# A change to a kernel

A Trainium2 kernel in raw Bass. Each change is traced through the code before it is run; then its result is given, and at the end why.

## The inputs

From the reference program:

~~~python
D_MODEL = 1024
BATCH = 1
SEQ = 256
DEPTH = 1
D_MIX = 512
N_BRANCH = 3
GLA_HEADS = 4
GLA_DK = 64
GLA_DV = 128
GLA_RANK = 16
GLA_TAU = 16.0
GLA_CHUNK = 64
POOL_WINDOWS = (2, 4, 8, 16)
POOL_GROUPS = 4
POOL_GC = D_MIX // POOL_GROUPS
MOBA_HEADS = 8
MOBA_DH = D_MIX // MOBA_HEADS
MOBA_BLOCK = 256
MOBA_TOPK = 3
MOBA_QBLOCK = 128
D_FF = -(-8 * D_MODEL // (3 * 256)) * 256
EPS = 1e-6
NEG = -1e30
IN_SIZES = (GLA_HEADS * GLA_DK, GLA_HEADS * GLA_DK, GLA_HEADS * GLA_DV, GLA_RANK,
            GLA_HEADS * GLA_DV, D_MIX, D_MIX, D_MIX, D_MIX, N_BRANCH * D_MODEL)
D_IN = sum(IN_SIZES)
D_FF_2 = 2816
HEAD_DIM = 64
NSA_HEADS = 8
NSA_KV_GROUPS = 2
NSA_HPG = NSA_HEADS // NSA_KV_GROUPS
CMP_BLOCK = 32
CMP_STRIDE = 16
CMP_HIDDEN = 256
SEL_BLOCK = 64
SEL_TOP_N = 16
SEL_Q_BLOCK = 64
WINDOW = 512
WIN_Q_BLOCK = 128
FOX_HEADS = 8
FOX_Q_BLOCK = 128
MEM_LEN = 256
MEM_HEADS = 4
MEM_HEAD_DIM = D_MODEL // MEM_HEADS
NUM_BUCKETS = 32
MAX_DISTANCE = 128
RMS_EPS = 1e-6
def setup_inputs(seed=0):
    out = dict(first_inputs(seed))
    for name, value in second_inputs(seed + 1).items():
        if name != "x":
            out[name + "_2"] = value
    return out
def setup_inputs(seed=0):
    import zlib
    import numpy as np
    out = dict(_drawn_inputs(seed))
    spreads = {}
    factors = {'gla_b_g': 2.933,
     'ffn1_norm_2': 8.0,
     'mix_norm_2': 8.0,
     'cmp_pos_k_2': 8.0,
     'cmp_pos_v_2': 3.42,
     'mem_q_norm_2': 8.0,
     'mem_kv_norm_2': 8.0,
     'ffn2_norm_2': 23.991,
     'final_norm_2': 8.378}
    for name, (base, spread) in spreads.items():
        noise = np.random.default_rng([zlib.crc32(name.encode()), seed]).standard_normal(out[name].shape)
        drawn = base * np.exp(spread * noise) if base else spread * noise
        out[name] = __import__('jax').numpy.asarray(drawn.astype(out[name].dtype))
    for name, factor in factors.items():
        out[name] = (out[name] * factor).astype(out[name].dtype)
    return out
~~~

## The kernel

This version passes the check below. Parts that the changes do not touch are left out, as marked.

~~~python
# ... lines 1 to 3 stand in the diff
from concourse import mybir
F32 = mybir.dt.float32
F32R = mybir.dt.float32r
U8 = mybir.dt.uint8
ALU = mybir.AluOpType
ACT = mybir.ActivationFunctionType
AX = mybir.AxisListType.X
NEG = -1e30
EPS = 1e-6
T = 256
D = 1024
# ... lines 15 to 17 left out
NSPL = 4
AHEAD = 2
START, ROOM = 16512, 212832
def _cols(*spans):
    return np.concatenate([np.arange(a, b) for a, b in spans])
def weight_chunks():
    out = []
    def add(name, weight, cols, rows):
        out.append((name, weight, cols, rows))
    def halves(name, weight, rows):
        for n in range(2):
            add(f"{name}{n}", weight, _cols((512 * n, 512 * n + 512)), rows)
    def ffn(name, gate, up, down):
        for c in range(11):
            add(f"{name}gu{c}", (gate, up), _cols((256 * c, 256 * c + 256)), D)
        halves(f"{name}dn", down, FF)
    add("qk", "w_in", _cols((256, 512), (0, 256)), D)
    for name, a, b in (("g1", 1024, 1040), ("gv", 512, 1024), ("gr", 1040, 1552),
                       ("pu", 1552, 2064), ("mq", 2064, 2576), ("mk", 2576, 3088), ("mv", 3088, 3600)):
# ... lines 37 to 45 stand in the diff
    w = "mix_w_in_2"
    add("qf", w, _cols((1304, 1816)), D)
    add("kf", w, _cols((1816, 2328)), D)
    add("vf", w, _cols((2328, 2840)), D)
    add("gf", w, _cols((2840, 2848), (1280, 1304)), D)
    add("kv", w, _cols((512, 576), (512, 576), (576, 640), (576, 640),
                       (640, 704), (640, 704), (704, 768), (704, 768)), D)
    add("qn", w, _cols(*[(64 * (4 * g + i), 64 * (4 * g + i) + 64) for i in range(4) for g in range(2)]), D)
# ... lines 54 to 57 left out
    for n in range(4):
        add(f"mkv{n}", "mem_w_kv_2", _cols((512 * n, 512 * n + 512)), D)
    halves("up1", "w_up_fox_2", 512)
    halves("up0", "w_up_nsa_2", 512)
    halves("mo", "mix_w_out_2", D)
    halves("cq", "mem_w_q_2", D)
    halves("co", "mem_w_o_2", D)
# ... lines 65 to 81 stand in the diff
C_ALL = 577 + 256
def constants():
    f = np.float32
# ... lines 85 to 98 left out
    parts = []
# ... lines 100 to 112 left out
    sel = np.zeros((8, 8, 128), f)
    for h in range(8):
        sel[h, h] = -1
# ... lines 116 to 121 left out
class Signal:
    counting = True
    def __init__(self, sem):
        self.sem, self.n, self.value = sem, 0, {}
    def did(self, *key):
        self.n += 1
        if Signal.counting:
            self.value[key] = self.n
        assert self.value[key] == self.n, (self.sem.name, key)
        return self.sem, 1
    def at(self, *key):
        return self.sem, self.value.get(key, 0) if Signal.counting else self.value[key]
class Landing:
    def __init__(self, sem, times=1):
        self.sem, self.times = sem, times
    def at(self):
        return self.sem, 16 * self.times
class Line:
    def __init__(self, e):
        self.e, self.seen = e, {}
# ... lines 142 to 151 left out
class Banks:
    def __init__(self, tiles, full, out):
        self.tiles, self.sem_full, self.sem_out, self.where = tiles, full, out, {}
        self.restart()
    def restart(self):
        self.turn, self.uses = {"big": 0, "small": 0}, [0] * 8
    def take(self, ring, *key):
        first, n = (0, 4) if ring == "big" else (4, 4)
# ... lines 160 to 174 left out
    def out(self, *key):
        b, n = self.where.get(key, (4, 0))
        return self.sem_out[b], n
# ... lines 178 to 189 stand in the diff
            "vsw": ("a", "n3"), "mkv0": ("b", "n4"), "mkv1": ("b", "n4"), "mkv2": ("a", "n4"), "mkv3": ("a", "n4"),
            "cq0": ("b", "n5"), "cq1": ("b", "n5")}
for _n in range(6):
# ... lines 193 to 195 left out
for _n in range(2):
    for _name, _of in (("br0", "gla"), ("br1", "pool"), ("br2", "yc"), ("wo", "mixed"), ("up1", "ofox"), ("up0", "onsa"),
                       ("mo", "y"), ("co", "co"), ("f0dn", "f0"), ("f1dn", "f1"), ("f2dn", "f2")):
        PRODUCTS[f"{_name}{_n}"] = ("a", _of)
for _n in range(11):
# ... lines 201 to 216 stand in the diff
        while split[0] <= min(u, n_units - 1):
            yield "split", None, 0, split[0]
            split[0] += 1
    def tick():
        for name in list(left):
            yield "step", name, 0, 0
            left[name] -= 1
            if not left[name]:
                del left[name]
                if name in THEN:
                    spawn(THEN[name])
    def drain(*names):
        names = names or tuple(left)
        while any(n in left for n in names):
            yield from tick()
    def spawn(name):
        left[name] = STEPS[name]
    def do(name):
        yield "do", name, 0, 0
    def product(name, mid={}):
        for j, u in enumerate(chunks[name]):
            yield from split_to(u + AHEAD)
            if j in mid:
                yield from mid[j]()
            yield "unit", name, j, u
            yield from tick()
        yield "end", name, 0, 0
    def at_once(name):
        def mid():
            spawn(name)
            yield from tick()
        return mid
    def ffn(i, mid={}):
# ... lines 250 to 259 stand in the diff
    yield from split_to(0)
    yield from do("half0_1")
    yield from split_to(AHEAD)
    yield from do("squares0")
    spawn("rest0")
    for name in ("qk", "g1", "gv"):
        yield from product(name)
# ... lines 267 to 272 left out
    moba = False
    for n in range(6):
        yield from product(f"gt{n}")
        if not moba and "gla" not in left:
            spawn("moba")
            moba = True
    yield from drain()
    if not moba:
# ... lines 281 to 296 stand in the diff
    yield from do("row2")
    yield from product("f0dn0", {10: drain})
    yield from product("f0dn1")
    yield from do("rms1")
# ... lines 301 to 307 stand in the diff
    spawn("w1")
    yield from product("qf", {1: at_once("second3")})
    for name in ("kf", "vf", "gf"):
        yield from product(name)
    spawn("gf_tokens")
    yield from drain("memory")
    spawn("fox")
    yield from product("kv")
    spawn("cmp")
    for name in ("qn", "ksw", "vsw"):
        yield from product(name)
    for n in range(4):
        yield from product(f"gg{n}")
    yield from drain("fox")
# ... lines 322 to 342 stand in the diff
    spawn("end_first")
    yield from product("f2dn1")
    yield from drain()
    yield from do("end")
def build(nc, io):
    with ExitStack() as ctx:
# ... lines 349 to 352 left out
        class Region:
            def __init__(self, tag, off):
                self.tag, self.off = tag, off
# ... lines 356 to 364 left out
        hT_hi, hT_lo = fix.new("hT_hi", [128, 8, T], F32R), fix.new("hT_lo", [128, 8, T], F32R)
# ... lines 366 to 383 left out
        br_hi, br_lo = m1.new("br_hi", [128, 8, T], F32R), m1.new("br_lo", [128, 8, T], F32R)
# ... lines 385 to 406 left out
        mixed = m1.new("mixed", [128, 2, D], off=r1)
# ... lines 408 to 410 left out
        yc = m1.new("yc", [128, 2, 512], off=gqk_off)
# ... lines 412 to 428 left out
        sel = m2.new("sel", [128, 8, 128])
# ... lines 430 to 435 left out
        w1 = [m2.new(f"w1{i}", [128, 16, 256], off=w1_off + 16384 * i) for i in range(2)]
# ... lines 437 to 445 left out
        rel = m2.new("rel", [128, 8 * 384])
# ... lines 447 to 458 left out
        onsa, ofox = m2.new("onsa", [128, 2, 512]), m2.new("ofox", [128, 2, 512])
# ... lines 460 to 472 left out
        co = cm.new("co", [128, 2, D])
# ... lines 474 to 480 left out
        def col(name, i):
            return cols[:, COLS[name][0] + i:COLS[name][0] + i + 1]
# ... lines 483 to 491 left out
        def signal(name):
            signals.append(Signal(sem(name)))
            return signals[-1]
        w_hi, w_lo, used = signal("weights_upper"), signal("weights_lower"), signal("unit_multiplied")
        x_hi, x_new = signal("features_upper"), signal("x_updated")
# ... lines 497 to 512 left out
        land.update({f"w1{i}": Landing(sem(f"l_w1{i}"), 4) for i in range(2)})
        units, chunks, _ = unit_plan()
        plan = list(order(chunks, len(units)))
        ends = {name: chunks[name][-1] for name in chunks}
        class Norm:
            def __init__(self, i, dst, src):
                self.i, self.name, self.dst, self.src = i, NORMS[i], dst, src
                self.ss, self.s2, self.r = (stat[:, 8 * i + a:8 * i + b] for a, b in ((0, 4), (4, 6), (6, 8)))
                self.rT = rTs[i % 2]
            def wide(self, p=128, n=2):
                return self.rT[0:p, :].unsqueeze(1).to_broadcast([p, n, T])
        def on_bank(tag):
            return lambda k: ps.out("x", tag, k // 2)
        parts = {f"n{i}": Split(hT_hi, hT_lo, 0, on_bank(f"n{i}")) for i in range(7)}
        parts["n4"] = Split(u_hi, u_lo, 0, on_bank("n4"))
# ... lines 528 to 534 stand in the diff
        parts["co"] = Split(oT_hi, oT_lo, 0, on_bank("co"))
        for _i in range(3):
            parts[f"f{_i}"] = Split(hid_hi, hid_lo, 0, lambda k, i=_i: hid_l.at(i, k // 2))
        norms = [Norm(i, f"n{i}", memx if i == 4 else x) for i in range(7)]
        def norm_of(name):
            return norms[int(PRODUCTS[name][1][1])]
# ... lines 541 to 548 stand in the diff
                return [((0, lower), (1, upper))]
            return [((0, lower[:2]), (1, upper[:2])), ((2, lower[2:]), (3, upper[2:]))]
        def score_heads(name, n):
# ... lines 552 to 566 left out
        def run(line, unit=None, split=None, end=None, do=None, tasks=None):
# ... lines 568 to 587 left out
        def tensor(q):
            e = q.e
            ps.restart()
            def unit(name, j, u):
                kind, of = PRODUCTS[name]
                xs, ids = parts[of], chunks[name]
                _, kt, n, k0 = units[u]
                hi = whi[u % NSPL][:, 0:kt * n].rearrange("p (k n) -> p k n", n=n)
                lo = wlo[u % NSPL][:, 0:kt * n].rearrange("p (k n) -> p k n", n=n)
# ... lines 597 to 602 left out
                for k in range(kt):
                    q.wait_ge(*xs.ready(k0 + k))
                q.wait_ge(*w_lo.at(u))
                first, last = j == 0, j == len(ids) - 1
# ... lines 607 to 652 left out
            def rest(i):
                yield
                yield
                yield
                across(i)
            def gla():
# ... lines 659 to 774 left out
            def moba():
# ... lines 776 to 824 left out
            def fox():
# ... lines 826 to 935 left out
            def memory():
# ... lines 937 to 943 left out
            def gf_tokens():
                yield
                s = ps.take("small", "gf_tokens")
                q.wait_ge(*ps.empty("gf_tokens"))
# ... lines 948 to 950 left out
                r.then_inc(*ps.filled("gf_tokens"))
            def mem_heads(g):
# ... lines 953 to 984 left out
                yield
                for qb in range(2):
# ... lines 987 to 993 stand in the diff
            def second(i):
                for t in range(2):
                    q.wait_ge(*x_at(i, 1, t))
                half(i, 1)
                yield from rest(i)
            def begin_half(n):
                q.wait_ge(*land["ident"].at())
                for t in range(2):
                    q.wait_ge(*land[f"x{t}"].at())
                half(0, n)
            def mixed_half(n):
                for t in range(2):
                    q.wait_ge(*gated.at("m", 2, n, t))
                turned("mixed", 4 * n, 4, lambda t: mixed[:, t, 512 * n:512 * n + 512])
            def y_half(n):
# ... lines 1009 to 1020 stand in the diff
                turned("yc", 0, 4, lambda t: yc[:, t, :])
            def turn_ofox():
                for qb in range(2):
                    q.wait_ge(*ps.out("fox", "values", qb))
                turned("ofox", 0, 4, lambda t: ofox[:, t, :])
            def turn_onsa():
                for qb in range(2):
                    q.wait_ge(*nsa_v.at("added", "win", qb))
                turned("onsa", 0, 4, lambda t: onsa[:, t, :])
            def rms(i):
                for n in range(2):
                    for t in range(2):
# ... lines 1033 to 1047 stand in the diff
            def split(u):
                _, k, n, _ = units[u]
                q.wait_ge(s_raw[u % NRAW], 16 * (u // NRAW + 1))
                if u >= NSPL:
                    q.wait_ge(*used.at(u - NSPL))
                e.activation(whi[u % NSPL][:, 0:k * n], raw[u % NRAW][:, 0:k * n], ACT.Copy).then_inc(*w_hi.did(u))
# ... lines 1054 to 1067 stand in the diff
            def square(out, in_, accum, *key):
                if squared.n:
                    q.wait_ge(squared.sem, squared.n)
# ... lines 1071 to 1075 left out
            def rows_out(name, out):
                m = norm_of(name)
                for t in range(2):
# ... lines 1079 to 1081 left out
                    e.activation(o, ps.tile(name, t)[:, 0:o.shape[-1]], ACT.Identity,
                                 scale=m.r[:, t:t + 1]).then_inc(*ps.emptied(name, t))
            def sigmoids(name, out):
                m = norm_of(name)
                for t in range(2):
                    q.wait_ge(*used.at(ends[name]))
                    q.wait_ge(*root.at(m.i))
                    e.activation(out[:, t, :], ps.tile(name, t)[:, :], ACT.Sigmoid,
                                 scale=m.r[:, t:t + 1]).then_inc(*ps.emptied(name, t))
            def out_gr():
                for t in range(2):
                    q.wait_ge(*used.at(ends["gr"]))
                    q.wait_ge(*root.at(0))
                    e.activation(gr[:, t, :], ps.tile("gr", t)[:, :], ACT.Silu,
                                 scale=norms[0].r[:, t:t + 1]).then_inc(*ps.emptied("gr", t))
# ... lines 1097 to 1100 left out
                    square(junk[:, :], ps.tile(name, t)[:, :], ss[:, 2 * n + t:2 * n + t + 1], "rms", i, n, t)
# ... lines 1102 to 1105 left out
            def turn(i, c):
                yield
                q.wait_ge(*hid_v.at(i, c))
                e.activation(hid_hi[:, 2 * c:2 * c + 2, :], hh[c % 2][:, :, :], ACT.Copy).then_inc(*hid_h.did(i, c))
                yield
            def gla():
# ... lines 1112 to 1120 left out
                e.activation(lab[:, :, :], lab[:, :, :], ACT.Exp, scale=-1.0).then_inc(*gla_a.did("exp"))
# ... lines 1122 to 1125 left out
                for pr in range(2):
                    q.wait_ge(*gla_v.at("levels"))
                    e.activation(lE[:, :, pr, :], lE[:, :, pr, :], ACT.Exp, scale=1.0 / 16).then_inc(*gla_a.did("decay", pr))
                    if pr == 0:
                        yield
                for pr in range(2):
                    for _ in range(6):
                        yield
                    for h in range(2 * pr, 2 * pr + 2):
                        q.wait_ge(*ps.full("gla_cross", h))
                        q.wait_ge(*gla_v.at("cleared"))
                        e.activation(acc[:, 2, h, :], ps.tile("gla_cross", h)[:, 0:128],
                                     ACT.Copy).then_inc(*ps.emptied("gla_cross", h))
# ... lines 1139 to 1178 left out
            def moba():
# ... lines 1180 to 1182 left out
            def fox():
# ... lines 1184 to 1195 left out
            def together(name):
# ... lines 1197 to 1204 left out
                def copied(qb, b):
                    q.wait_ge(*ps.full(name, "turned", qb, b))
                    e.activation(PTs[qb][:, b:b + 4, :], ps.tile(name, "turned", qb, b)[:, :].rearrange("p (i t) -> p i t", i=4),
                                 ACT.Copy).then_inc(*ps.emptied(name, "turned", qb, b))
# ... lines 1209 to 1221 left out
            def cmp():
# ... lines 1223 to 1227 left out
                def copied(i):
                    q.wait_ge(*ps.full("gel", i))
                    e.activation(gel[i][:, :, :], ps.tile("gel", i)[:, 0:64].rearrange("p (f c) -> p f c", f=2)[:, :, 0:30],
                                 ACT.Copy).then_inc(*ps.emptied("gel", i))
# ... lines 1232 to 1244 left out
            def memory():
# ... lines 1246 to 1253 left out
            def gf_tokens():
                yield
                q.wait_ge(*ps.full("gf_tokens"))
                e.activation(gf[:, :, :], ps.tile("gf_tokens")[:, 0:64].rearrange("p (t c) -> p t c", t=2),
                             ACT.Sigmoid).then_inc(*ps.emptied("gf_tokens"))
            def mem_heads(g):
                for qb in range(2):
                    s = ps.tile("mem", "scores", g, qb)
                    p2 = s[:, :].rearrange("p (i t) -> p i t", i=2)
                    mx, total = small("m2", 2, "mem", "peak", g, qb), small("m2", 2, "mem", "sums", g, qb)
                    q.wait_ge(*mem_v.at("peak", g, qb))
                    for i in range(2):
                        r = e.activation(cP[:, qb, 2 * g + i, :], p2[:, i, :], ACT.Exp, bias=mx[:, i:i + 1],
                                         accum_out=total[:, i:i + 1])
                    r.then_inc(*mem_a.did("exp", g, qb))
                yield
                q.wait_ge(*ps.full("mem", "turned", g, 1))
                e.activation(cPT[:, 1, 4 * g:4 * g + 4, :],
                             ps.tile("mem", "turned", g, 1)[:, :].rearrange("p (i t) -> p i t", i=4),
                             ACT.Copy).then_inc(*ps.emptied("mem", "turned", g, 1))
                yield
# ... lines 1275 to 1281 stand in the diff
                squares(i, 0)
            def second(i):
                half(i, 1)
                for t in range(2):
                    q.wait_ge(*x_at(i, 1, t))
# ... lines 1287 to 1298 stand in the diff
                for n in range(2):
                    for t in range(2):
                        q.wait_ge(*x_at(i, n, t))
                    squares(i, n)
            def begin():
                q.wait_ge(*ones_set.at())
                e.activation(junk[:, 0:1], ones[:, 0:1], ACT.Copy).then_inc(*warm.did())
# ... lines 1306 to 1316 left out
            def end_first():
                yield
                last_sums(0)
            def end():
                last_sums(1)
                er = small("all", 2, "end", "r")
                for t in range(2):
                    q.wait_ge(*root.at("end"))
                    q.wait_ge(*end_v.at("first", t))
                    q.wait_ge(*used.at(ends["f2dn1"]))
                    e.activation(xe[:, t, 0:512], xrow[:, t, :], ACT.Identity,
                                 scale=er[:, t:t + 1]).then_inc(*end_a.did(t))
# ... lines 1329 to 1342 left out
            for n in range(2):
                ended[f"mkv{2 + n}"] = lambda n=n: rows_out(f"mkv{2 + n}", cv[:, :, 512 * n:512 * n + 512])
                ended[f"wo{n}"] = lambda n=n: out_rms(0, f"wo{n}", n)
                ended[f"f0dn{n}"] = lambda n=n: out_rms(1, f"f0dn{n}", n)
            for i in range(3):
                for c in range(11):
                    ended[f"f{i}gu{c}"] = lambda i=i, c=c: out_gu(i, c)
# ... lines 1350 to 1362 stand in the diff
            def split(u):
                _, k, n, _ = units[u]
                h, r = whi[u % NSPL][:, 0:k * n], raw[u % NRAW][:, 0:k * n]
                q.wait_ge(*w_hi.at(u))
                e.tensor_tensor(wlo[u % NSPL][:, 0:k * n], r, h.bitcast(F32), ALU.subtract).then_inc(*w_lo.did(u))
# ... lines 1368 to 1383 stand in the diff
            def rstd(y, n, stage, *key):
                v, w = small(stage, n, "rstd", "v", *key), small(stage, n, "rstd", "w", *key)
                q.wait_ge(*root_v.at("power", *key))
                e.tensor_tensor(w, v, y, ALU.mult).then_inc(*polish.did(1, *key))
                q.wait_ge(*polish.at(1, *key))
                e.tensor_tensor(w, w, y, ALU.mult).then_inc(*polish.did(2, *key))
                q.wait_ge(*polish.at(2, *key))
                e.tensor_scalar(w, w, -0.5, 1.5, ALU.mult, ALU.add).then_inc(*polish.did(3, *key))
                q.wait_ge(*polish.at(3, *key))
                e.tensor_tensor(y, y, w, ALU.mult).then_inc(*root.did(*key))
            def norm_root(i):
# ... lines 1395 to 1397 left out
                e.tensor_tensor(m.s2, m.ss[:, 0:2], m.ss[:, 2:4], ALU.add).then_inc(*sums.did(i))
# ... lines 1399 to 1410 left out
            def rest(i):
                norm_root(i)
                yield
                yield
                yield
                across(i)
            def kept(name, out, scale=1.0):
                m = norm_of(name)
                for i in range(2):
                    p2 = ps.tile(name, i)[:, :].rearrange("p (i t) -> p i t", i=2)
                    q.wait_ge(*used.at(ends[name]))
                    q.wait_ge(*ps.out("across", m.i))
                    e.scalar_tensor_tensor(out=out[:, 2 * i:2 * i + 2, :], in0=p2, scalar=scale if name != "qk" or i == 1 else 1.0,
                                           in1=m.wide(), op0=ALU.mult, op1=ALU.mult).then_inc(*ps.emptied(name, i))
            def few(name, n, out):
# ... lines 1426 to 1428 left out
                e.tensor_tensor(out[0:n, :], ps.tile(name, 0)[0:n, 0:T], m.rT[0:n, :],
                                ALU.mult).then_inc(*ps.emptied(name, 0))
            def out_gr():
                for t in range(2):
# ... lines 1433 to 1435 left out
                    e.tensor_tensor(g4, g4, gnw[:, :].unsqueeze(1).to_broadcast([128, 4, 128]),
                                    ALU.mult).then_inc(*gr_v.did(t))
                e.memset(pu[:, :, 0:16], 0.0).then_inc(*pu_z.did())
            def out_pu():
                for i in range(2):
                    p2 = ps.tile("pu", i)[:, :].rearrange("p (i t) -> p i t", i=2)
                    q.wait_ge(*used.at(ends["pu"]))
                    q.wait_ge(*ps.out("across", 0))
                    e.tensor_tensor(pu[:, 2 * i:2 * i + 2, 16:272], p2, norms[0].wide(),
                                    ALU.mult).then_inc(*ps.emptied("pu", i))
# ... lines 1446 to 1465 left out
            def rms(i):
                ss, s2, r = (small("all", n, "rms", i, w) for n, w in ((4, "ss"), (2, "s2"), (2, "r")))
                e.tensor_tensor(s2, ss[:, 0:2], ss[:, 2:4], ALU.add).then_inc(*sums.did("rms", i))
                rstd(r, 2, "all", "rms", i)
                for n in range(2):
                    for t in range(2):
                        xx, ff_ = x[:, t, 512 * n:512 * n + 512], fb[i][:, t, 512 * n:512 * n + 512]
                        q.wait_ge(*root.at("rms", i))
                        q.wait_ge(*ps.out(f"{('wo', 'f0dn')[i]}{n}", t))
                        e.scalar_tensor_tensor(out=xx, in0=ff_, scalar=r[:, t:t + 1], in1=xx, op0=ALU.mult,
                                               op1=ALU.add).then_inc(*x_new.did(i + 1, n, t))
                half(i + 1, 0)
                half(i + 1, 1)
# ... lines 1479 to 1484 left out
            def out_gu(i, c):
# ... lines 1486 to 1488 left out
                for j in range(2):
                    p2 = ps.tile(f"f{i}gu{c}", j)[:, :].rearrange("p (i t) -> p i t", i=2)
# ... lines 1491 to 1504 left out
            def gla():
# ... lines 1506 to 1644 left out
            def moba():
# ... lines 1646 to 1649 left out
                    e.tensor_tensor(o, s, spread(rec, 64), ALU.mult).then_inc(*ps.emptied("moba", "values", qb))
                yield from attention("moba", out, [land["alibi"].at(), ps.full("x", "gla", 1)])
            def fox():
# ... lines 1653 to 1666 left out
                    e.tensor_tensor(o, s, spread(rec, 64), ALU.mult).then_inc(*ps.emptied("fox", "values", qb))
# ... lines 1668 to 1732 left out
                        s = ps.tile("cmp", "scores", i)[:, 64 * qb:64 * qb + 64].rearrange("p (h c) -> p h c", h=4)[:, :, 0:n]
# ... lines 1734 to 1742 left out
                    e.tensor_tensor(P, P, spread(mx, n), ALU.subtract).then_inc(*peak.did("cmp", qb))
# ... lines 1744 to 1761 left out
                                      ps.tile("cmp", "turned", qb, i)[0:n, :].rearrange("p (h t) -> p h t", h=4)
# ... lines 1763 to 1768 left out
                                    ps.tile("cmp", "values", qb)[:, :].rearrange("p (h d) -> p h d", h=8), spread(cc, 64),
# ... lines 1770 to 1777 left out
            def selected(w, name):
                def out(qb, s, rec):
                    cc = stat_of(name, "gate", qb)
                    o = onsa[:, qb, :].rearrange("p (h d) -> p h d", h=8)
                    e.tensor_tensor(cc, rec, gf[:, qb, 16 + 8 * w:24 + 8 * w], ALU.mult).then_inc(*nsa_v.did("gate", name, qb))
                    q.wait_ge(*nsa_v.at("gate", name, qb))
                    if w or qb:
                        q.wait_ge(*(nsa_v.at("added", name, 0) if qb else nsa_v.at("added", "sel", 1)))
                    e.tensor_tensor(otmp[:, :, :], s, spread(cc, 64), ALU.mult).then_inc(*ps.emptied(name, "values", qb))
                    q.wait_ge(*ps.out(name, "values", qb))
                    q.wait_ge(*(nsa_v.at("added", "sel", qb) if w else ps.out("cmp", "values", qb)))
                    e.tensor_tensor(o, o, otmp[:, :, :], ALU.add).then_inc(*nsa_v.did("added", name, qb))
# ... lines 1790 to 1799 left out
            def memory():
# ... lines 1801 to 1806 left out
            def out_kv():
                for i in range(2):
                    s = ps.tile("kv", i)
                    p2 = s[:, :].rearrange("p (i t) -> p i t", i=2)
                    q.wait_ge(*used.at(ends["kv"]))
                    q.wait_ge(*ps.out("across", 3))
                    e.tensor_tensor(p2, p2, norms[3].wide(), ALU.mult).then_inc(*kv_v.did(i))
# ... lines 1814 to 1824 left out
            def out_ksw():
                p2 = ps.tile("ksw", 0)[:, :].rearrange("p (i t) -> p i t", i=2)
                q.wait_ge(*used.at(ends["ksw"]))
                q.wait_ge(*ps.out("across", 3))
                e.tensor_tensor(ksw[:, :, :], p2, norms[3].wide(), ALU.mult).then_inc(*ps.emptied("ksw", 0))
            def mem_heads(g):
                for qb in range(2):
                    p2 = ps.tile("mem", "scores", g, qb)[:, :].rearrange("p (i t) -> p i t", i=2)
                    mx, total, rec = (small("m2", 2, "mem", w, g, qb) for w in ("peak", "sums", "inverse"))
                    q.wait_ge(*ps.full("mem", "scores", g, qb))
                    e.tensor_reduce(mx, p2, AX, ALU.max).then_inc(*mem_v.did("max", g, qb))
                    q.wait_ge(*mem_v.at("max", g, qb))
                    e.tensor_scalar(mx, mx, -1.0, None, ALU.mult).then_inc(*mem_v.did("peak", g, qb))
                    q.wait_ge(*mem_a.at("exp", g, qb))
                    e.reciprocal(rec, total).then_inc(*ps.emptied("mem", "scores", g, qb))
                yield
                q.wait_ge(*ps.full("mem", "turned", g, 0))
                e.tensor_copy(cPT[:, 0, 4 * g:4 * g + 4, :],
                              ps.tile("mem", "turned", g, 0)[:, :].rearrange("p (i t) -> p i t", i=4)
                              ).then_inc(*ps.emptied("mem", "turned", g, 0))
                yield
                for qb in range(2):
                    rec = small("m2", 2, "mem", "inverse", g, qb)
                    o = co[:, qb, 512 * g:512 * g + 512].rearrange("p (i d) -> p i d", i=2)
                    q.wait_ge(*ps.full("mem", "values", g, qb))
                    q.wait_ge(*ps.out("mem", "scores", g, qb))
                    e.tensor_tensor(o, ps.tile("mem", "values", g, qb)[:, :].rearrange("p (i d) -> p i d", i=2),
                                    spread(rec, 256), ALU.mult).then_inc(*ps.emptied("mem", "values", g, qb))
# ... lines 1853 to 1869 stand in the diff
                q.wait_ge(*land["tbl"].at())
                e.memset(tbl[32:33, :], NEG).then_inc(*tbl_v.did("masked"))
            def end_first():
                yield
                for t in range(2):
                    q.wait_ge(*x_at(7, 0, t))
                    q.wait_ge(*land["row3"].at())
                    e.tensor_tensor(xrow[:, t, :], x[:, t, 0:512], row[:, 0:512], ALU.mult).then_inc(*end_v.did("first", t))
            def end():
                es, e2, er = (small("all", n, "end", w) for n, w in ((4, "ss"), (2, "s2"), (2, "r")))
                for n in range(2):
                    q.wait_ge(*squared.at("end", n, 1))
                e.tensor_tensor(e2, es[:, 0:2], es[:, 2:4], ALU.add).then_inc(*sums.did("end"))
                rstd(er, 2, "all", "end")
                q.wait_ge(*root.at("end"))
                q.wait_ge(*used.at(ends["f2dn1"]))
                for t in range(2):
                    e.scalar_tensor_tensor(out=xe[:, t, 512:1024], in0=x[:, t, 512:1024], scalar=er[:, t:t + 1],
                                           in1=row[:, 512:1024], op0=ALU.mult, op1=ALU.mult).then_inc(*end_v.did("second", t))
# ... lines 1889 to 1892 left out
            for n in range(2):
# ... lines 1894 to 1902 left out
                ended[f"co{n}"] = lambda n=n: out_sum(6, f"co{n}", n, 1.0)
# ... lines 1904 to 1907 left out
                for c in range(11):
                    ended[f"f{i}gu{c}"] = lambda i=i, c=c: out_gu(i, c)
# ... lines 1910 to 1923 stand in the diff
            def power(y, total, n, mean, stage, *key):
                v = small(stage, n, "rstd", "v", *key)
                e.tensor_scalar(v, total, mean, EPS, ALU.mult, ALU.add).then_inc(*root_v.did("var", *key))
# ... lines 1927 to 1929 left out
            def rest(i):
                q.wait_ge(*sums.at(i))
                power(norms[i].r, norms[i].s2, 2, 1.0 / D, "all", i)
                for _ in range(3):
                    yield
            def rms(i):
                q.wait_ge(*sums.at("rms", i))
                power(small("all", 2, "rms", i, "r"), small("all", 2, "rms", i, "s2"), 2, 1.0 / D, "all", "rms", i)
            def second(i):
                yield from rest(i)
            def memory():
# ... lines 1941 to 1943 left out
            def gla():
# ... lines 1945 to 1950 left out
            def pool():
# ... lines 1952 to 1957 left out
                e.tensor_tensor(t1[:, :, 1:272], pu[:, :, 1:272], pu[:, :, 0:271], ALU.add).then_inc(*pool_g.did(2))
                q.wait_ge(*pool_g.at(2))
                e.tensor_tensor(t2[:, 1:4, 3:272], t1[:, 1:4, 3:272], t1[:, 1:4, 1:270], ALU.add).then_inc(*pool_g.did(4))
                yield
                q.wait_ge(*pool_g.at(4))
                e.tensor_tensor(t1[:, 2:4, 7:272], t2[:, 2:4, 7:272], t2[:, 2:4, 3:268], ALU.add).then_inc(*pool_g.did(8))
                q.wait_ge(*pool_g.at(8))
                e.tensor_tensor(t2[:, 3, 15:272], t1[:, 3, 15:272], t1[:, 3, 7:264], ALU.add).then_inc(*pool_g.did("windows"))
# ... lines 1966 to 1980 left out
            def end():
                q.wait_ge(*sums.at("end"))
# ... lines 1983 to 1988 left out
        def sync(q):
# ... lines 1990 to 2000 left out
            def moba():
# ... lines 2002 to 2013 left out
            def mixer2():
# ... lines 2015 to 2050 left out
            def end():
# ... lines 2052 to 2088 left out
def lay_out(inputs):
    arrays = {n: np.ascontiguousarray(inputs[n]) for n in _RAW}
    units, chunks, total = unit_plan()
    flat = np.empty(total, np.float32)
    for name, weight, cols, rows in weight_chunks():
        ws = weight if isinstance(weight, tuple) else (weight,)
        w = np.concatenate([np.asarray(inputs[n])[0][:, cols] for n in ws], 1)
        for u in chunks[name]:
            off, k, n, k0 = units[u]
# ... lines 2098 to 2121 left out
~~~

## The check

Each version is built for the chip and then run in the instruction-level simulator with its race detector on. The run must end, and the outputs must be finite and agree with the reference within bounds. A version can fail by a data race, a semaphore race, a deadlock, NaN or inf, wrong values, a read of memory that it has not written, or a refusal by the build. The simulator fills memory that was never written with NaN and refuses most reads of bytes that still belong to an earlier tile. The race detector takes semaphore waits and drains, with what follows from them, as order. Queue order serves between TensorE's matmuls and transposes, except in the row-tile case below; on another engine it does not order a compute instruction's write after an earlier compute instruction's read, whatever the distance. It also counts as data races, when nothing orders them, two engines on one PSUM bank and 32-partition quadrant, reads included; two matmuls from different row tiles of one tiling mode into one bank and quadrant; and two Pool instructions in which different Q7 cores both read or both write the same 16 partitions, the cores being counted from each operand's start partition. A wait on an engine's compute instruction covers its earlier compute instructions. Most reads of SBUF or PSUM bytes last written under another tensor's name are refused, padding included.

## Change 1, to the kernel above

~~~diff
--- before.py
+++ after.py
@@ -1,3 +1,4 @@
+import itertools
 from contextlib import ExitStack
 import numpy as np
 import concourse.bass as bass
@@ -37,9 +38,9 @@
         add(name, "w_in", _cols((a, b)), D)
     for n in range(6):
         add(f"gt{n}", "w_in", _cols((3600 + 512 * n, 4112 + 512 * n)), D)
-    halves("br0", "w_branch_a", 512)
-    halves("br1", "w_branch_b", 512)
-    halves("br2", "w_branch_c", 512)
+    for n in range(2):
+        for i in range(3):
+            add(f"br{i}{n}", "w_branch_" + "abc"[i], _cols((512 * n, 512 * n + 512)), 512)
     halves("wo", "w_out", D)
     ffn("f0", "ffn_w_gate", "ffn_w_up", "ffn_w_down")
     ffn("f1", "ffn1_w_gate_2", "ffn1_w_up_2", "ffn1_w_down_2")
@@ -65,17 +66,20 @@
     ffn("f2", "ffn2_w_gate_2", "ffn2_w_up_2", "ffn2_w_down_2")
     return out
 def unit_plan():
-    units, chunks, at = [], {}, 0
+    units, chunks, at, held = [], {}, 0, []
     for name, weight, cols, rows in weight_chunks():
         n = len(cols) * (2 if isinstance(weight, tuple) else 1)
         kt = min(rows // 128, max(1, UNIT // n))
-        ids = []
-        for k0 in range(0, rows // 128, kt):
-            k = min(kt, rows // 128 - k0)
-            ids.append(len(units))
+        held.append([(name, k0, min(kt, rows // 128 - k0), n) for k0 in range(0, rows // 128, kt)])
+        if name in ("wo0", "mo0", "co0"):
+            continue
+        if len(held) == 2:
+            held = [a[i:i + 2] for i in (0, 2) for a in held]
+        for name, k0, k, n in itertools.chain(*held):
+            chunks.setdefault(name, []).append(len(units))
             units.append((at, k, n, k0))
             at += 128 * k * n
-        chunks[name] = ids
+        held = []
     return units, chunks, at
 MASKS = [1, 2, 4, 8, 16, 32, 64]
 C_ID, C_CM, C_INV, C_ROW, C_RST = 0, 128, 512, 576, 577
@@ -178,12 +182,15 @@
     def emptied(self, *key):
         return self.sem_out[self.where.get(key, (4, 0))[0]], 1
 class Split:
-    def __init__(self, hi, lo, first, ready):
-        self.hi, self.lo, self.first, self.ready = hi, lo, first, ready
+    def __init__(self, hi, lo, first, ready, second=None):
+        self.hi, self.lo, self.first, self.ready, self.second = hi, lo, first, ready, second
+    def of(self, f, n):
+        hi, lo, first = self.second if self.second and f >= 4 else (self.hi, self.lo, self.first)
+        return hi[:, first + f:first + f + n, :], lo[:, first + f:first + f + n, :]
     def h(self, k):
-        return self.hi[:, self.first + k, :]
+        return self.of(k, 1)[0][:, 0, :]
     def l(self, k):
-        return self.lo[:, self.first + k, :]
+        return self.of(k, 1)[1][:, 0, :]
 PRODUCTS = {"qk": ("b", "n0"), "g1": ("s", "n0"), "gv": ("a", "n0"), "gr": ("a", "n0"), "pu": ("b", "n0"),
             "mq": ("b", "n0"), "mk": ("b", "n0"), "mv": ("a", "n0"), "qf": ("b", "n3"), "kf": ("b", "n3"),
             "vf": ("a", "n3"), "gf": ("s", "n3"), "kv": ("b", "n3"), "qn": ("b", "n3"), "ksw": ("b", "n3"),
@@ -201,16 +208,16 @@
     for _name, _of in (("f0", "n1"), ("f1", "n2"), ("f2", "n6")):
         PRODUCTS[f"{_name}gu{_n}"] = ("b", _of)
 NORMS = ("norm_mix_pre", "norm_ffn_pre", "ffn1_norm_2", "mix_norm_2", "mem_kv_norm_2", "mem_q_norm_2", "ffn2_norm_2")
-STEPS = {"gla": 25, "pool": 5, "moba": 15, "fox": 13, "cmp": 9, "sel": 8, "win": 8, "mixed_first": 2, "rel": 8, "memory": 12, "w1": 17,
-         "gf_tokens": 2, "y_first": 2, "mem0": 4, "mem1": 4, "end_first": 2}
+STEPS = {"gla": 25, "pool": 5, "moba": 15, "fox": 13, "cmp": 9, "sel": 8, "win": 8, "mixed_first": 1, "mixed_second": 1, "yc": 1, "onsa": 1, "rel": 8, "memory": 12, "w1": 17,
+         "gf_tokens": 2, "y_first": 1, "y_second": 1, "mem0": 4, "mem1": 4, "end_first": 2}
 for _i in range(7):
     STEPS[f"rest{_i}"] = 4
 for _i in (3, 5, 6):
-    STEPS[f"first{_i}"], STEPS[f"second{_i}"] = 2, 4
+    STEPS[f"first{_i}"], STEPS[f"second{_i}"] = 1, 4
 for _i in range(3):
     for _n in range(11):
         STEPS[f"turn{_i}_{_n}"] = 3
-THEN = {"fox": "sel", "sel": "win"}
+THEN = {"moba": "yc", "fox": "sel", "sel": "win"}
 def order(chunks, n_units):
     left, split = {}, [0]
     def split_to(u):
@@ -250,10 +257,17 @@
         for c in range(11):
             yield from product(f"f{i}gu{c}", mid if c == 0 else {})
             spawn(f"turn{i}_{c}")
-    def residual(name, i, mid):
-        yield from product(f"{name}0", mid)
-        spawn(f"first{i}")
-        yield from product(f"{name}1")
+    def woven(name, then):
+        halves = [f"{name}0", f"{name}1"]
+        for j, n in ((j, n) for first in (0, 2) for n in halves for j in (first, first + 1)):
+            u = chunks[n][j]
+            yield from split_to(u + AHEAD)
+            yield "unit", n, j, u
+            yield from tick()
+            if j == 3:
+                yield "end", n, 0, 0
+                if n == halves[0] and then:
+                    spawn(then)
         yield from drain()
     yield from do("begin")
     yield from do("half0_0")
@@ -281,16 +295,10 @@
         spawn("moba")
         yield from drain()
     for n in range(2):
-        yield from product(f"br0{n}")
-    yield from do("yc")
-    for n in range(2):
-        yield from product(f"br1{n}")
-    yield from product("br20")
-    spawn("mixed_first")
-    yield from product("br21")
-    yield from drain()
-    yield from product("wo0", {2: lambda: do("mixed_second")})
-    yield from product("wo1")
+        for i in range(3):
+            yield from product(f"br{i}{n}")
+        spawn(("mixed_first", "mixed_second")[n])
+    yield from woven("wo", None)
     yield from do("rms0")
     spawn("rest1")
     yield from ffn(0)
@@ -301,7 +309,10 @@
     spawn("rest2")
     yield from do("early")
     yield from ffn(1)
-    yield from residual("f1dn", 3, {10: drain})
+    yield from product("f1dn0", {10: drain})
+    spawn("first3")
+    yield from product("f1dn1")
+    yield from drain()
     yield from do("mixer2")
     spawn("rel")
     spawn("memory")
@@ -322,21 +333,22 @@
     for n in range(4):
         yield from product(f"mkv{n}")
     yield from do("ofox")
-    for n in range(2):
-        yield from product(f"up1{n}")
+    yield from product("up10")
     yield from drain("cmp", "sel", "win")
-    yield from do("onsa")
+    spawn("onsa")
+    yield from product("up11")
     yield from product("up00")
     spawn("y_first")
     yield from product("up01")
     yield from drain()
-    yield from residual("mo", 5, {2: lambda: do("y_second")})
+    spawn("y_second")
+    yield from woven("mo", "first5")
     yield from product("cq0", {1: at_once("second5")})
     spawn("mem0")
     yield from product("cq1")
     spawn("mem1")
-    yield from drain(*[n for n in left if n != "mem1"])
-    yield from residual("co", 6, {2: drain})
+    yield from tick()
+    yield from woven("co", "first6")
     yield from do("row3")
     yield from ffn(2, {1: at_once("second6")})
     yield from product("f2dn0", {10: drain})
@@ -528,7 +540,7 @@
         parts["gla"] = Split(br_hi, br_lo, 0, on_bank("gla"))
         parts["pool"] = Split(br_hi, br_lo, 4, on_bank("pool"))
         parts["yc"] = Split(hT_hi, hT_lo, 0, on_bank("yc"))
-        parts["mixed"] = Split(br_hi, br_lo, 0, on_bank("mixed"))
+        parts["mixed"] = Split(hT_hi, hT_lo, 4, on_bank("mixed"), (br_hi, br_lo, 0))
         parts["ofox"] = Split(u_hi, u_lo, 0, on_bank("ofox"))
         parts["onsa"] = Split(u_hi, u_lo, 4, on_bank("onsa"))
         parts["y"] = Split(u_hi, u_lo, 0, on_bank("y"))
@@ -541,8 +553,11 @@
         SUMMED = {3: "f1dn", 5: "mo", 6: "co", 7: "f2dn"}
         def x_at(i, n, t):
             return ps.out(f"{SUMMED[i]}{n}", t) if i in SUMMED else x_new.at(i, n, t)
-        def group(tag, f, n=2):
-            return parts[tag].first + f, parts[tag].first + f + n
+        def once(work):
+            def task():
+                work()
+                yield from ()
+            return task
         def score_pairs(name, qb):
             lower, upper = ((0, 2, 4, 6), (1, 3, 5, 7)) if name in ("moba", "fox") else ((0, 1, 2, 3), (4, 5, 6, 7))
             if qb == 0:
@@ -987,7 +1002,6 @@
                     q.wait_ge(*ps.out("mem", "values", g, qb))
                 turned("co", 4 * g, 4, lambda t: co[:, t, 512 * g:512 * g + 512])
             def first(i):
-                yield
                 for t in range(2):
                     q.wait_ge(*x_at(i, 0, t))
                 half(i, 0)
@@ -1009,12 +1023,6 @@
                 for t in range(2):
                     q.wait_ge(*gated.at("y", 0, n, t))
                 turned("y", 4 * n, 4, lambda t: y2[:, t, 512 * n:512 * n + 512])
-            def mixed_first():
-                yield
-                mixed_half(0)
-            def y_first():
-                yield
-                y_half(0)
             def turn_yc():
                 for qb in range(2):
                     q.wait_ge(*ps.out("moba", "values", qb))
@@ -1033,15 +1041,17 @@
                         q.wait_ge(*x_at(i, n, t))
                     half(i, n)
             run(q, unit=unit,
-                do={"half0_0": lambda: begin_half(0), "half0_1": lambda: begin_half(1), "yc": turn_yc,
-                    "mixed_second": lambda: mixed_half(1), "rms0": lambda: rms(1), "rms1": lambda: rms(2),
-                    "ofox": turn_ofox, "onsa": turn_onsa, "y_second": lambda: y_half(1)},
+                do={"half0_0": lambda: begin_half(0), "half0_1": lambda: begin_half(1),
+                    "rms0": lambda: rms(1), "rms1": lambda: rms(2),
+                    "ofox": turn_ofox},
                 tasks={"gla": gla, "pool": pool, "moba": moba, "fox": fox, "cmp": cmp, "sel": lambda: selected(0, "sel"),
                        "win": lambda: selected(1, "win"), "rel": rel_bias,
                        "memory": memory, "gf_tokens": gf_tokens, "mem0": lambda: mem_heads(0),
-                       "mem1": lambda: mem_heads(1), "mixed_first": mixed_first, "y_first": y_first,
+                       "mem1": lambda: mem_heads(1), "mixed_first": once(lambda: mixed_half(0)),
+                       "mixed_second": once(lambda: mixed_half(1)), "yc": once(turn_yc), "onsa": once(turn_onsa),
+                       "y_first": once(lambda: y_half(0)), "y_second": once(lambda: y_half(1)),
                        "rest0": lambda: rest(0), "rest1": lambda: rest(1), "rest2": lambda: rest(2),
-                       "first3": lambda: first(3), "first5": lambda: first(5), "first6": lambda: first(6),
+                       "first3": once(lambda: first(3)), "first5": once(lambda: first(5)), "first6": once(lambda: first(6)),
                        "second3": lambda: second(3), "second5": lambda: second(5), "second6": lambda: second(6)})
         def scalar(q):
             e = q.e
@@ -1054,14 +1064,14 @@
             def upper(tag, f0, n, scale=None):
                 for f in range(f0, f0 + n, 2):
                     p2 = ps.tile("x", tag, f // 2)[:, :].rearrange("p (i t) -> p i t", i=2)
-                    a, b = group(tag, f)
+                    hi, _ = parts[tag].of(f, 2)
                     q.wait_ge(*ps.full("x", tag, f // 2))
                     if scale is None:
-                        e.activation(parts[tag].hi[:, a:b, :], p2, ACT.Copy).then_inc(*x_hi.did(tag, f // 2))
+                        e.activation(hi, p2, ACT.Copy).then_inc(*x_hi.did(tag, f // 2))
                     else:
                         q.wait_ge(*land["cols"].at())
-                        e.activation(parts[tag].hi[:, a, :], p2[:, 0, :], ACT.Identity, scale=col(scale, f))
-                        e.activation(parts[tag].hi[:, a + 1, :], p2[:, 1, :], ACT.Identity,
+                        e.activation(hi[:, 0, :], p2[:, 0, :], ACT.Identity, scale=col(scale, f))
+                        e.activation(hi[:, 1, :], p2[:, 1, :], ACT.Identity,
                                      scale=col(scale, f + 1)).then_inc(*x_hi.did(tag, f // 2))
             def half(i, n):
                 upper(norms[i].dst, 4 * n, 4, norms[i].name)
@@ -1275,7 +1285,6 @@
                 yield
                 upper("co", 4 * g, 4)
             def first(i):
-                yield
                 half(i, 0)
                 for t in range(2):
                     q.wait_ge(*x_at(i, 0, t))
@@ -1287,12 +1296,6 @@
                 squares(i, 1)
                 for _ in range(3):
                     yield
-            def mixed_first():
-                yield
-                upper("mixed", 0, 4)
-            def y_first():
-                yield
-                upper("y", 0, 4)
             def rms(i):
                 half(i, 0)
                 half(i, 1)
@@ -1350,13 +1353,14 @@
             turns = {f"turn{i}_{c}": lambda i=i, c=c: turn(i, c) for i in range(3) for c in range(11)}
             run(q, split=split, end=ended,
                 do={"begin": begin, "half0_0": lambda: half(0, 0), "half0_1": lambda: half(0, 1), "squares0": squares0,
-                    "yc": lambda: upper("yc", 0, 4), "mixed_second": lambda: upper("mixed", 4, 4),
                     "rms0": lambda: rms(1), "rms1": lambda: rms(2), "ofox": lambda: upper("ofox", 0, 4),
-                    "onsa": lambda: upper("onsa", 0, 4), "y_second": lambda: upper("y", 4, 4), "end": end},
+                    "end": end},
                 tasks={"gla": gla, "pool": pool, "moba": moba, "fox": fox, "cmp": cmp, "sel": lambda: together("sel"), "win": lambda: together("win"), "memory": memory,
                        "gf_tokens": gf_tokens, "mem0": lambda: mem_heads(0), "mem1": lambda: mem_heads(1),
-                       "mixed_first": mixed_first, "y_first": y_first, "end_first": end_first,
-                       "first3": lambda: first(3), "first5": lambda: first(5), "first6": lambda: first(6),
+                       "mixed_first": once(lambda: upper("mixed", 0, 4)), "mixed_second": once(lambda: upper("mixed", 4, 4)),
+                       "yc": once(lambda: upper("yc", 0, 4)), "onsa": once(lambda: upper("onsa", 0, 4)),
+                       "y_first": once(lambda: upper("y", 0, 4)), "y_second": once(lambda: upper("y", 4, 4)), "end_first": end_first,
+                       "first3": once(lambda: first(3)), "first5": once(lambda: first(5)), "first6": once(lambda: first(6)),
                        "second3": lambda: second(3), "second5": lambda: second(5), "second6": lambda: second(6), **turns})
         def vector(q):
             e = q.e
@@ -1368,16 +1372,15 @@
             def lower(tag, f0, n, scale=None):
                 for f in range(f0, f0 + n, 2):
                     p2 = ps.tile("x", tag, f // 2)[:, :].rearrange("p (i t) -> p i t", i=2)
-                    a, b = group(tag, f)
-                    hi, lo = parts[tag].hi, parts[tag].lo
+                    hi, lo = parts[tag].of(f, 2)
                     q.wait_ge(*x_hi.at(tag, f // 2))
                     if scale is None:
-                        r = e.tensor_tensor(lo[:, a:b, :], p2, hi[:, a:b, :].bitcast(F32), ALU.subtract)
+                        r = e.tensor_tensor(lo, p2, hi.bitcast(F32), ALU.subtract)
                     else:
                         for i in range(2):
                             r = e.scalar_tensor_tensor(
-                                out=lo[:, a + i, :], in0=p2[:, i, :], scalar=col(scale, f + i),
-                                in1=hi[:, a + i, :].bitcast(F32), op0=ALU.mult, op1=ALU.subtract)
+                                out=lo[:, i, :], in0=p2[:, i, :], scalar=col(scale, f + i),
+                                in1=hi[:, i, :].bitcast(F32), op0=ALU.mult, op1=ALU.subtract)
                     r.then_inc(*ps.emptied("x", tag, f // 2))
             def half(i, n):
                 lower(norms[i].dst, 4 * n, 4, norms[i].name)
@@ -1853,17 +1856,10 @@
                 yield
                 lower("co", 4 * g, 4)
             def first(i):
-                yield
                 half(i, 0)
             def second(i):
                 half(i, 1)
                 yield from rest(i)
-            def mixed_first():
-                yield
-                lower("mixed", 0, 4)
-            def y_first():
-                yield
-                lower("y", 0, 4)
             def begin():
                 e.memset(ones[:, :], 1.0).then_inc(*ones_set.did())
             def mixer2():
@@ -1910,14 +1906,14 @@
             turns = {f"turn{i}_{c}": lambda i=i, c=c: turn(i, c) for i in range(3) for c in range(11)}
             run(q, split=split, end=ended,
                 do={"begin": begin, "half0_0": lambda: half(0, 0), "half0_1": lambda: half(0, 1),
-                    "yc": lambda: lower("yc", 0, 4), "mixed_second": lambda: lower("mixed", 4, 4),
                     "rms0": lambda: rms(0), "rms1": lambda: rms(1), "ofox": lambda: lower("ofox", 0, 4),
-                    "onsa": lambda: lower("onsa", 0, 4), "y_second": lambda: lower("y", 4, 4), "mixer2": mixer2, "end": end},
+                    "mixer2": mixer2, "end": end},
                 tasks={"gla": gla, "pool": pool, "moba": moba, "fox": fox, "cmp": cmp, "sel": lambda: selected(0, "sel"), "win": lambda: selected(1, "win"), "rel": rel_bias, "memory": memory,
-                       "mem0": lambda: mem_heads(0), "mem1": lambda: mem_heads(1), "mixed_first": mixed_first,
-                       "y_first": y_first, "end_first": end_first, "rest0": lambda: rest(0), "rest1": lambda: rest(1),
-                       "rest2": lambda: rest(2), "first3": lambda: first(3), "first5": lambda: first(5),
-                       "first6": lambda: first(6), "second3": lambda: second(3), "second5": lambda: second(5),
+                       "mem0": lambda: mem_heads(0), "mem1": lambda: mem_heads(1), "mixed_first": once(lambda: lower("mixed", 0, 4)), "mixed_second": once(lambda: lower("mixed", 4, 4)),
+                       "yc": once(lambda: lower("yc", 0, 4)), "onsa": once(lambda: lower("onsa", 0, 4)),
+                       "y_first": once(lambda: lower("y", 0, 4)), "y_second": once(lambda: lower("y", 4, 4)), "end_first": end_first, "rest0": lambda: rest(0), "rest1": lambda: rest(1),
+                       "rest2": lambda: rest(2), "first3": once(lambda: first(3)), "first5": once(lambda: first(5)),
+                       "first6": once(lambda: first(6)), "second3": lambda: second(3), "second5": lambda: second(5),
                        "second6": lambda: second(6), **turns})
         def gpsimd(q):
             e = q.e
~~~

### Trace

1. Hunks in order.
 - `import itertools`.
 - `weight_chunks`: branch weights go from br00, br01, br10, ... to br00, br10, br20, br01, br11, br21.
 - `unit_plan`: wo, mo and co halves are laid out two units at a time.
 - `Split`: a `second` place for features 4 and up, with `of`.
 - `STEPS`/`THEN`: one-step tasks; `yc` follows `moba`.
 - `order`: `woven` replaces `residual`; `yc`, `onsa`, `mixed_second` and `y_second` become tasks; the drain before co becomes one tick.
 - `parts["mixed"]`: features 0-3 in hT 4-7, features 4-7 in br 4-7.
 - `group` becomes `once`; four engine programs rename their tasks. `upper` and `lower` index through `of`.
 - No semaphore, pool size or tensor is added.

2. Does the unit numbering agree with the plan? The unit count per product comes from `{10: drain}` on f0dn0: 2816 rows are 22 k-tiles, index 10 is the last unit, so kt is 2 at n = 512. A 1024-row half thus has 4 units.
 For wo0, `continue` leaves it in `held`; wo1 makes the length 2; `[a[i:i + 2] for i in (0, 2) for a in held]` gives wo0 j0-1, wo1 j0-1, wo0 j2-3, wo1 j2-3. `woven` iterates first, then halves, then j: the same order. With wo0 j0 = u, chunks are wo0 = u, u+1, u+4, u+5 and wo1 = u+2, u+3, u+6, u+7. `split_to(u + AHEAD)` and `used` therefore advance in unit order. `ends` takes the last entry, u+5 and u+7, which is right. `halves` emits wo1, mo1 and co1 directly after their first halves. Branch order in `weight_chunks` equals the new loop in `order`, and up10, up11, up00, up01 is unchanged. `lay_out` goes through `chunks[name]` and `units[u]`, so the data follow.

3. Two accumulation groups are now open together: wo0 and wo1, kind "a", two token tiles each, 4 banks of the big ring (`(0, 4)`). Do they share a bank? Four tiles on four banks in turn do not. The Trainium skill's PSUM page says `first_mm` clears only its own bank and quadrants, so separate banks leave the partial sums alone. wo1 j0 needs the banks of the preceding product (br21) emptied; its "end" event is earlier in the plan. A task taking a big bank meanwhile would wrap onto an open group; `gf_tokens` visibly uses "small", but the take lines of `mem_heads` and `turned` are left out. A product open for four ticks beside fox or moba would meet the same wrap if tasks took big banks freely, which speaks for small.

4. `once`: the first `next` runs `work()` and ends the generator. The old `mixed_first` with 2 steps ended the same way on its second `next`, and `rest` with three yields has 4 steps, so ending on the last step is the established form. One step matches `STEPS` 1. `first{i}` loses its `yield` in all three engines and its count falls from 2 to 1.

5. `yc` writes hT 0-3, which gr, pu, mq, mk, mv and gt0-gt5 read as n0. Can it start before gt5 is done? Where gla is spawned is left out; the earliest place is after gv. Then gr, pu, mq, mk, mv give 20 ticks, gt0 reaches 24, gt1 reaches 25 and finishes gla; moba is spawned after gt1. gt2 to gt5 give 16 ticks; moba's 15th falls in gt5 j2. `tick` walks `list(left)`, a snapshot, so yc steps in the tick after gt5 j3 has been issued. A later gla spawn only moves yc later.
 The scalar write waits on `ps.full("x", tag, f // 2)`, set by a transpose behind gt5's last matmul; TensorE completes matmuls in program order by the skill's TensorE page, so every n0 read is over. `lower` waits on `x_hi`, which follows. No overlap.

6. If moba is still left at `yield from drain()`, `names = tuple(left)` is fixed at the start and yc is not in it. Is yc then missing at br20? It steps on the first tick of br00, two products earlier. `turn_yc` waits on moba's values being out, whose step came earlier in the plan on VectorE.

7. `mixed` places. Features 0-3: `of(f, 2)` gives hT 4+f, so 4-7. mixed_first steps during br01; br01 reads br 0-3 (gla), br11 br 4-7 (pool), br21 hT 0-3 (yc). None is overwritten. The former n0 data in hT 4-7 have their last reader in gt5. Features 4-7: `second` is `(br_hi, br_lo, 0)`, so br 4-7, pool's place, last read by br11. mixed_second's transposes wait on `gated.at("m", 2, 1, t)`, and TensorE issues them after br21. Closed.
 wo0 j0 and j1 read features 0-3, wo0 j2 needs 4-7; mixed_second steps in the tick after wo0 j0. Its producers are the branch ends, all earlier in the plan. After wo, `rms0` transposes come behind the last wo matmul, so hT may be overwritten.

8. The branch outputs now run (i, n) as (0,0), (1,0), (2,0), (0,1)... Does the gating function wait on a key that is now later, such as (i-1, 1) before (i, 0)? Those VectorE lines are left out. Printed waits use the keys of the same n (`"m", 2, n, t`), and columns 512n to 512n+512 of `mixed` are disjoint by n. Nothing printed shows a fault; the point stays unseen.

9. `onsa` steps during up11 (512 rows, 2 units), before up00 needs it. It writes u 4-7, whose n4 data were read by mkv; up10 and up11 read u 0-3. `drain("cmp", "sel", "win")` precedes, so the wait on "added win" is served. y_first writes u 0-3 during up01, which reads u 4-7; readers up10 and up11 precede on TensorE. y_second writes u 4-7 after mo0 j0; mo0 j0-1 and mo1 j0-1 read u 0-3, and up01 is done. mo0 j2 comes later.

10. co: mem0 has 4 steps and cq1 has 4 ticks, so mem0 is complete. second5 finishes within cq0. mem1 takes one step in the bare tick, then steps after co0 j0, co0 j1 and co1 j0: 4 in all, `turned("co", 4, 4, ...)` in the last. Scalar and vector have three yields and `upper`/`lower` in the fourth step. co0 j2, the first reader of features 4-7, follows. mem1's scores need cq1, whose "end" precedes the spawn.

11. first5 and first6 are spawned after the "end" of mo0 and co0, so `x_at(i, 0, t)` is served by an earlier event; they step after mo1 j2 or co1 j2. They write n5 or n6 to hT while mo reads u and co reads oT; cq's reads of hT precede. second5 and second6 come after the drain, when mo1 and co1 have ended.

12. New operands: `hi` of `of` is [128, 2, T], the same shape as `p2`; `hi[:, i, :].bitcast(F32)` indexes a slice as `m.ss[:, 0:2]` already does. `h(k)` returns `[:, 0, :]` of a one-wide slice, the old address. All remain SBUF operands starting at partition 0. Names removed from `do` are in `tasks` on TensorE, ScalarE and VectorE, and the plan yields them as steps.

13. Weighing: the riskiest new access is yc's write over hT 0-3 near gt5; it is closed by `q.wait_ge(*ps.full("x", tag, f // 2))` behind gt5 j3 in TensorE order. What remains is unseen: the gating order of step 8, where a stale key would give a deadlock. The forecast is a pass.

Verdict before the run: it passes the check (chance of passing: 83 in 100).

### Result

The version passed the check. It also gave the right result on a Trainium2 chip.

## Why change 1 passed

A near version failed with a data race:

~~~text
RaceCondition: Single-core race (core 0)
WRITE(m2_u_hi_132) without proper synchronization with prior op READ(m2_u_hi_132) which is PE instruction #5109, but this WRITE is only synchronized with PE instructions through #5091.
Prior Instruction I-10216 :  PE Matmult out=[dt.float32@ps2_set:[[512, 128], [1, 256]]] in=[dt.float32r@m2_u_hi_132_set+1024:[[2048, 128], [1, 256]], dt.float32r@wlo0_60_set+256:[[1024, 128], [1, 128]]] start_tensor_calc=False stop_tensor_calc=False tile_size=(128, 128) tile_position=(0, 0) 
[cut]
~~~

From that version to this one:

~~~diff
--- before.py
+++ after.py
@@ -218,5 +218,5 @@
     for _n in range(11):
         STEPS[f"turn{_i}_{_n}"] = 3
-THEN = {"moba": "yc", "fox": "sel", "sel": "win", "win": "onsa"}
+THEN = {"moba": "yc", "fox": "sel", "sel": "win"}
 def order(chunks, n_units):
     left, split = {}, [0]
@@ -334,7 +334,8 @@
         yield from product(f"mkv{n}")
     yield from do("ofox")
-    for n in range(2):
-        yield from product(f"up1{n}")
-    yield from drain("cmp", "sel", "win", "onsa")
+    yield from product("up10")
+    yield from drain("cmp", "sel", "win")
+    spawn("onsa")
+    yield from product("up11")
     yield from product("up00")
     spawn("y_first")
~~~

The place that broke in the near version is `u`. It holds n4 for the mkv products (`parts["n4"] = Split(u_hi, u_lo, 0, ...)`), and `onsa` writes features 4 to 7 of the same tensor.

The near version had `"win": "onsa"` in `THEN`, so `onsa` started as soon as `win` ran out of steps, wherever the plan then stood. Its message names a write of `m2_u_hi` ordered after PE only through #5091, while matmul #5109 still reads that tensor. The reader's offset 1024 is feature 4 if counted in elements (4 × 256). Its 128-column weight slice and 256-wide output fit a "b" product, so mkv0 or mkv1 is likely. The writer is not printed; likely it is ScalarE's `upper("onsa", 0, 4)`. Its `q.wait_ge(*ps.full("x", tag, f // 2))` covers only PE work up to the transposes, which were then issued before that matmul.

Here `spawn("onsa")` stands after `product("up10")` and the drain, so its transposes are issued behind every mkv matmul. The check counts a wait on an engine's compute instruction as covering its earlier compute instructions, and the TensorE page states that matmuls complete in program order. The same wait therefore covers the last n4 read. up11 reads `u` features 0 to 3, a disjoint part.

The trace in hindsight. The forecast was right. Step 9 decided it: it names mkv as the reader of the n4 data in `u` 4 to 7 and up11 as a reader of 0 to 3 only. Step 13 ranked `yc` over hT as the riskiest access; the near run broke at `u`, under the same kind of wait. One slip has no bearing on the forecast: step 1 says that four engine programs rename their tasks, but the diff changes three, TensorE, ScalarE and VectorE, as step 12 says. The recounts hold: moba's 15th tick in gt5 j2 (given a gla spawn right after gv), mem1's four steps before co0 j2, and the 2+2 unit weave. Step 3 rested on left-out bank users, step 5 on the left-out gla spawn and step 8 on left-out gating waits; the result settles all three for this version.

To carry over. When a task that overwrites a shared operand buffer is started by another task's end rather than at a fixed place in the plan, check that its transposes are issued after the buffer's last matmul reader, since the writer's wait covers TensorE only up to those transposes.
